# A change to a kernel

A Trainium2 kernel in Tile. Each change is traced through the code before it is run; then its result is given, and at the end why.

## The inputs

From the reference program:

~~~python
D_MODEL = 1024
BATCH = 1
SEQ = 512
DEPTH = 2
HEAD_DIM = 64
N_SLOTS = D_MODEL // HEAD_DIM
SB_HEADS = N_SLOTS // 2
SB_WIDTH = SB_HEADS * HEAD_DIM
DIFF_HEADS = N_SLOTS // 4
DIFF_VDIM = 2 * HEAD_DIM
DIFF_WIDTH = DIFF_HEADS * DIFF_VDIM
DIFF_QK_WIDTH = DIFF_HEADS * 2 * HEAD_DIM
EVEN_IN = 3 * SB_WIDTH + 2 * DIFF_QK_WIDTH + DIFF_WIDTH
DIL_HEADS = N_SLOTS
ODD_IN = 3 * DIL_HEADS * HEAD_DIM
DIL_BRANCHES = ((128, 1), (512, 4), (2048, 16))
W_MAX = 2048
Q_BLOCK = 128
NUM_BUCKETS = 32
MAX_DISTANCE = 128
D_FF = 4 * D_MODEL
PLE_DIM = 256
N_EVEN = (DEPTH + 1) // 2
N_ODD = DEPTH // 2
NORM_EPS = 1e-6
SUBLN_EPS = 1e-5
NEG = -1e30
kernel_name = "hybrid_stickbreak_diff_dilated_trunk"
_drawn_inputs = setup_inputs
def setup_inputs(seed: int = 0) -> dict:
    key = jax.random.key(seed)
    ks = jax.random.split(key, 24)
    nrm = jax.random.normal
    f32 = jnp.float32
    D = D_MODEL
    return {
        "x": nrm(ks[0], (BATCH, SEQ, D), f32),
        "p": nrm(ks[1], (DEPTH, BATCH, SEQ, PLE_DIM), f32),
        "t5_table": 0.5 * nrm(ks[2], (NUM_BUCKETS, N_SLOTS), f32),
        "w_in_even": nrm(ks[3], (N_EVEN, D, EVEN_IN), f32) * D ** -0.5,
        "w_out_even": nrm(ks[4], (N_EVEN, SB_WIDTH + DIFF_WIDTH, D), f32) * (SB_WIDTH + DIFF_WIDTH) ** -0.5,
        "lambda_q1": 0.1 * nrm(ks[5], (N_EVEN, HEAD_DIM), f32),
        "lambda_k1": 0.1 * nrm(ks[6], (N_EVEN, HEAD_DIM), f32),
        "lambda_q2": 0.1 * nrm(ks[7], (N_EVEN, HEAD_DIM), f32),
        "lambda_k2": 0.1 * nrm(ks[8], (N_EVEN, HEAD_DIM), f32),
        "subln_g": 1.0 + 0.02 * nrm(ks[9], (N_EVEN, DIFF_VDIM), f32),
        "w_in_odd": nrm(ks[10], (N_ODD, D, ODD_IN), f32) * D ** -0.5,
        "w_out_odd": nrm(ks[11], (N_ODD, DIL_HEADS * HEAD_DIM, D), f32) * (DIL_HEADS * HEAD_DIM) ** -0.5,
        "norm_mix_g": 1.0 + 0.02 * nrm(ks[12], (DEPTH, D), f32),
        "norm_mlp_g": 1.0 + 0.02 * nrm(ks[13], (DEPTH, D), f32),
        "w_mlp_up": nrm(ks[14], (DEPTH, D, D_FF), f32) * D ** -0.5,
        "w_mlp_down": nrm(ks[15], (DEPTH, D_FF, D), f32) * D_FF ** -0.5,
        "norm_ple_g": 1.0 + 0.02 * nrm(ks[16], (DEPTH, D), f32),
        "w_ple_gate": nrm(ks[17], (DEPTH, D, D), f32) * D ** -0.5,
        "w_ple_proj": nrm(ks[18], (DEPTH, PLE_DIM, D), f32) * PLE_DIM ** -0.5,
        "final_norm_g": 1.0 + 0.02 * nrm(ks[19], (D,), f32),
    }
def setup_inputs(seed=0):
    import zlib
    import numpy as np
    out = dict(_drawn_inputs(seed))
    spreads = {}
    factors = {'lambda_q1': 8.0,
     'lambda_k2': 2.956,
     'subln_g': 5.209,
     'norm_mix_g': 2.82,
     'norm_mlp_g': 2.744,
     'norm_ple_g': 8.0,
     'final_norm_g': 2.841}
    for name, (base, spread) in spreads.items():
        noise = np.random.default_rng([zlib.crc32(name.encode()), seed]).standard_normal(out[name].shape)
        drawn = base * np.exp(spread * noise) if base else spread * noise
        out[name] = __import__('jax').numpy.asarray(drawn.astype(out[name].dtype))
    for name, factor in factors.items():
        out[name] = (out[name] * factor).astype(out[name].dtype)
    return out
~~~

## The kernel

This version passes the check below. Parts that the changes do not touch are left out, as marked.

~~~python
import math
from contextlib import ExitStack
from itertools import chain
import numpy as np
import concourse.bass as bass
import concourse.tile as tile
from concourse import mybir
from concourse.masks import make_identity
from concourse._compat import with_exitstack
F32 = mybir.dt.float32
F32R = mybir.dt.float32r
I32 = mybir.dt.int32
AF = mybir.ActivationFunctionType
ALU = mybir.AluOpType
AX = mybir.AxisListType
P = 128
D = 1024
S = 512
KT = D // P
QT = S // P
HD = 64
FF = 4 * D
PLE = 256
DEPTH = 2
NORM_EPS = 1e-6
SUBLN_EPS = 1e-5
LAMBDA_INIT = 0.8 - 0.6 * math.exp(-0.3 * 0)
BIG = 1e30
UL = 640
WARM = 10
PVLAG = 2
GROUPS = ((2, 3, 0, 1), (0, 1, 2, 3))
def _bucket(dist):
    n = np.maximum(dist, 0)
    nf = np.maximum(n, 1).astype(np.float32)
    large = 16 + (np.log(nf / np.float32(16)) / np.float32(math.log(8.0)) * np.float32(16)).astype(np.int32)
    return np.where(n < 16, n, np.minimum(large, 31))
# ... lines 38 to 57 left out
):
    nc = tc.nc
    uid = [0]
    def nm(s):
        uid[0] += 1
        return f"{s}_{uid[0]}"
    cpool = ctx.enter_context(tc.tile_pool(name="cpool", bufs=1))
    dpool = ctx.enter_context(tc.tile_pool(name="dpool", bufs=1, space=bass.MemoryType.DRAM))
    wpool = ctx.enter_context(tc.tile_pool(name="wpool", bufs=2))
    apool = ctx.enter_context(tc.tile_pool(name="apool", bufs=8))
    spool = ctx.enter_context(tc.tile_pool(name="spool", bufs=8))
    psum = ctx.enter_context(tc.tile_pool(name="psum", bufs=2, space=bass.MemoryType.PSUM))
    def const(shape, name, dtype=F32):
        return cpool.tile(shape, dtype, tag=name, name=name)
    T_BUFS = {"e": 5, "tmp": 1, "tmp2": 3}
    mix = []
    def t2k(tag, pool=None, dtype=F32):
        return (pool or (mix[0] if tag in ("tmp", "tmp2") else spool)).tile([P, S], dtype, tag=tag, name=nm(tag), bufs=T_BUFS.get(tag, 2))
    def col(name="c"):
        return spool.tile([P, 1], F32, tag="col", name=nm(name), bufs=24)
    PS_BUFS = {"mm": 2, "sc": 2, "tp": 2, "pv": 2}
    def ps(tag):
        return psum.tile([P, S], F32, tag=tag, name=nm(tag), bufs=PS_BUFS[tag])
    wide = ["mm", "mm", "sc", "sc", "tp", "tp", "pv", "pv"]
    wide_i = [0]
    def ps_wide():
        t = ps(wide[wide_i[0] % 8])
        wide_i[0] += 1
        return t
    lo_eng = [nc.gpsimd]
    def wload(src):
        raw = wpool.tile([P, src.shape[-1]], F32, tag="raw", name=nm("raw"), bufs=2)
        nc.sync.dma_start(raw, src)
        return raw
    def wsplit(raw, i, nk, n, pool=None):
        bufs = 3 if pool is None else 4
        hi = (pool or wpool).tile([P, nk, n], F32R, tag="wh", name=nm("wh"), bufs=bufs)
        lo = (pool or wpool).tile([P, nk, n], F32R, tag="wl", name=nm("wl"), bufs=bufs)
        src = raw[:, i * nk * n:(i + 1) * nk * n].rearrange("p (k c) -> p k c", k=nk)
        nc.scalar.activation(hi, src, AF.Copy)
        if lo_eng[0] is nc.gpsimd:
            for x in range(2):
                kx = slice(x * nk // 2, (x + 1) * nk // 2)
                nc.gpsimd.tensor_tensor(lo[:, kx], src[:, kx], hi[:, kx].bitcast(F32), op=ALU.subtract)
        else:
            nc.vector.tensor_tensor(lo, src, hi.bitcast(F32), op=ALU.subtract)
        return hi, lo
    def block(src, nk, n):
        raw = wload(src)
        return [wsplit(raw, i, nk, n) for i in range(src.shape[-1] // (nk * n))]
    warm_end = []
    def mm3(acc, lh, ll, rh, rl, start, stop):
        mm = nc.tensor.matmul(acc, lh, rh, start=start, stop=False)
        if warm_end:
            order(mm.ins, warm_end.pop())
        nc.tensor.matmul(acc, lh, rl, start=False, stop=False)
        nc.tensor.matmul(acc, ll, rh, start=False, stop=stop)
    def lin(acc, wh, wl, ahl, k0, nk, start=True, stop=True):
        for k in range(nk):
            ah, al = ahl[k0 + k]
            mm3(acc, wh[:, k], wl[:, k], ah, al, start and k == 0, stop and k == nk - 1)
    def lin_units(accs, ws, ahl, k0, nk, outer):
        pairs = [(i, k) for k in range(nk) for i in range(len(accs))] if outer else \
            [(i, k) for i in range(len(accs)) for k in range(nk)]
        for i, k in pairs:
            ah, al = ahl[k0 + k]
            mm3(accs[i], ws[i][0][:, k], ws[i][1][:, k], ah, al, k == 0, k == nk - 1)
            yield 2.0
    def run(units):
        for _ in units:
            pass
    LEAD = 8.0
    def interleave(units, total, steps):
        spent, at = -LEAD, 0
        for cost in units:
            spent += cost
            while at < len(steps) and at * (total - LEAD) < spent * len(steps):
                steps[at]()
                at += 1
        for step in steps[at:]:
            step()
    last_split = []
    def split_tile(src, scale=None, bufs=8):
        hi = apool.tile([P, S], F32R, tag="hi", name=nm("hi"), bufs=bufs)
        lo = apool.tile([P, S], F32R, tag="lo", name=nm("lo"), bufs=bufs)
        if scale is None:
            nc.scalar.activation(hi, src, AF.Copy)
            nc.vector.tensor_tensor(lo, src, hi.bitcast(F32), op=ALU.subtract)
        else:
            last_split[:] = [nc.scalar.activation(hi, src, AF.Copy, scale=scale).ins]
            nc.vector.scalar_tensor_tensor(lo, src, scale, hi.bitcast(F32), op0=ALU.mult, op1=ALU.subtract)
        return hi, lo
    ident = const([P, P], "ident")
    make_identity(nc, ident)
    ones_d = t2k("e")[:, 0:P]
    nc.vector.memset(ones_d, 1.0 / D)
    ones_r = const([P, P], "ones_r", F32R)
    nc.vector.tensor_copy(ones_r, ones_d)
    eps_n = const([P, 1], "eps_n")
    nc.vector.memset(eps_n, NORM_EPS)
    eps_s = const([P, 1], "eps_s")
    nc.vector.memset(eps_s, SUBLN_EPS)
    mask = t2k("e")[:, 0:P]
    nc.gpsimd.memset(mask, 0.0)
    nc.gpsimd.affine_select(
        out=mask, in_=mask, compare_op=ALU.is_gt, fill=-BIG, base=0,
        pattern=[[-1, P]], channel_multiplier=1,
    )
    sbmask = const([P, P], "sbmask", F32R)
    nc.vector.tensor_copy(sbmask, mask)
    ident_r = const([P, P], "ident_r", F32R)
    nc.vector.tensor_copy(ident_r, ident)
    def rsqrt(y, t, mean, eps, eps_t, scale=1.0, tables=None):
        ln = nc.scalar.activation(y, mean, AF.Ln, bias=eps_t, scale=scale)
        if tables is not None:
            order(ln.ins, tables)
        nc.scalar.activation(y, y, AF.Exp, scale=-0.5)
        nc.vector.tensor_tensor(t, y, y, op=ALU.mult)
        nc.vector.scalar_tensor_tensor(t, mean, eps / scale, t, op0=ALU.add, op1=ALU.mult)
        nc.vector.scalar_tensor_tensor(y, t, 3.0 / scale, y, op0=ALU.subtract, op1=ALU.mult)
    def use_tables(after):
        ins = nc.scalar.preload_act_table_set("natural_log_exp_and_others").ins
        for a in after:
            order(ins, a)
        return ins
    def order(later, earlier):
        tc.add_manual_dep(
            later, earlier.name,
            mybir.DependencyInfo(mybir.DependencyClass.NoSync, mybir.DependencyReason.DATA),
            reason="activation tables")
    class Norm:
        def __init__(self, kind, layer):
            self.kind, self.layer, self.hl, self.acc = kind, layer, {}, None
        def done(self, k, stats=True, dma=None):
            self.hl[k] = split_tile(h[k], gcol(self.kind, self.layer, k))
            if stats:
                self.stats(k, dma=dma)
        def stats(self, k, after=(), dma=None):
            sq = dma if dma is not None and self.acc is not None else t2k("e" if self.acc else "rstd")
            act = nc.scalar.activation(sq, h[k], AF.Square)
            for a in after:
                order(act.ins, a)
            if self.acc is None:
                self.acc = sq
            elif dma is not None:
                nc.gpsimd.dma_start(self.acc, sq, accum_op=ALU.add)
            else:
                nc.vector.tensor_tensor(self.acc, self.acc, sq, op=ALU.add)
        def finish(self, tables=None):
            mp = ps("tp")
            hi, lo = t2k("e", dtype=F32R), t2k("e", dtype=F32R)
            nc.scalar.activation(hi, self.acc, AF.Copy)
            nc.vector.tensor_tensor(lo, self.acc, hi.bitcast(F32), op=ALU.subtract)
            nc.tensor.matmul(mp, ones_r, hi, start=True, stop=False)
            nc.tensor.matmul(mp, ones_r, lo, start=False, stop=True)
            rsqrt(self.acc, t2k("e"), mp, NORM_EPS, eps_n, tables=tables)
            return self.acc
        def parts(self):
            return [self.hl[k] for k in range(KT)]
    def newton(y, x, t):
        nc.vector.tensor_tensor(t, y, y, op=ALU.mult)
        nc.vector.scalar_tensor_tensor(t, t, -0.5, x, op0=ALU.mult, op1=ALU.mult)
        nc.vector.scalar_tensor_tensor(y, t, 1.5, y, op0=ALU.add, op1=ALU.mult)
    def rsqrt_cols(dst, x, t):
        nc.vector.tensor_scalar(dst.bitcast(I32), x.bitcast(I32), 1, None, op0=ALU.arith_shift_right)
        nc.vector.tensor_scalar(
            dst.bitcast(I32), dst.bitcast(I32), -1, 0x5F3759DF, op0=ALU.mult, op1=ALU.add)
        for _ in range(3):
            newton(dst, x, t)
    def tok_cols(rstd):
        rp = ps("tp")
        for t in range(QT):
            nc.tensor.transpose(rp[:, t * P:(t + 1) * P], rstd[:, t * P:(t + 1) * P], ident)
        rc = spool.tile([P, QT], F32, tag="rcol", name=nm("rcol"), bufs=2)
        nc.vector.tensor_scalar(rc, rp.rearrange("p (t c) -> p t c", c=P)[:, :, 0], -0.5, None, op0=ALU.mult)
        return rc
    h = [const([P, S], f"h{k}") for k in range(KT)]
    gcols = const([P, 49], "gcols")
    gsub = const([P, 1], "gsub")
    neglam = const([P, 1], "neglam")
    def gcol(kind, layer, k):
        j = 16 * kind + 8 * layer + k
        return gcols[:, j:j + 1]
# ... lines 241 to 245 left out
    raw0 = wpool.tile([P, 2 * KT * P], F32, tag="raw", name=nm("raw"), bufs=2)
    raw0v = raw0.rearrange("p (i k c) -> p i k c", i=2, k=KT)
    src0 = w_in[0, 0].rearrange("p (i k c) -> p i k c", i=2, k=KT)
    blk0 = [tuple(wpool.tile([P, KT, P], F32R, tag=t, name=nm(t), bufs=3) for t in ("wh", "wl")) for _ in range(2)]
# ... lines 250 to 256 left out
        norm.done(k, stats=False)
# ... lines 258 to 262 left out
    urow = dpool.tile([2, 16, UL], F32, tag="urow", name="urow")
    def prepare():
        a, b, c, d = (mix[0].tile([P, S], F32, tag="bias", name=nm("prep"), bufs=4) for _ in range(4))
# ... lines 266 to 289 left out
    pjd = dpool.tile([DEPTH, KT, P, S], F32, tag="pjd", name="pjd")
    def ple_units(layer):
        raw = wpool.tile([P, 2 * KT * P], F32, tag="raw", name=nm("raw"), bufs=2)
# ... lines 293 to 295 left out
        for c in range(2):
            wh, wl = wsplit(raw, c, 2, 512)
            for i in range(4):
# ... lines 299 to 306 left out
                t = mix[0].tile([P, S], F32, tag="bias", name=nm("pjt"), bufs=4) if i % 2 else t2k("tmp2")
                nc.scalar.activation(t, acc, AF.Copy)
                nc.sync.dma_start(pjd[layer, 4 * c + i], t)
    KLB = 2
    kl_i = [0]
    def mixer(layer, norm, nxt):
        st = ExitStack()
        mpool = st.enter_context(tc.tile_pool(name=f"mpool{layer}", bufs=2))
        mix[:] = [mpool]
        klz = [[mpool.tile([P, S], F32R, tag=f"klz{s}{x}", name=nm("klz"), bufs=1) for x in range(KLB)]
# ... lines 317 to 320 left out
        NSLOT = 13
        pth = [mpool.tile([P, NSLOT, P], F32R, tag=f"pth{i}", name=nm("pth"), bufs=1) for i in range(2)]
        ptl = [mpool.tile([P, NSLOT, P], F32R, tag=f"ptl{i}", name=nm("ptl"), bufs=1) for i in range(2)]
# ... lines 324 to 328 left out
        def statistics():
            if not layer:
                for k in range(KT):
                    norm.stats(k, last_split)
            stat["rstd"] = norm.finish(use_tables(sig_tail) if layer else None)
        nblk = [0]
        def next_block():
            nblk[0] += 1
            return w_in[layer, nblk[0] - 1]
        first = []
        lead_in = ["sc", "sc", "mm", "mm", "pv", "tp"]
        oT = [mpool.tile([P, S], F32, tag=f"o{k}", name=nm("o"), bufs=1) for k in range(KT)]
        def project(g, cur):
# ... lines 342 to 344 left out
            v = mpool.tile([P, QT, 512], F32R, tag="v", name=nm("v"), bufs=2)
# ... lines 346 to 363 left out
            def evacuate_values(t, acc):
                sc = stat["rcol"][:, t:t + 1]
                if kind == "diff":
                    src = acc
                    vh, vl = v[:, t, 0:256], v[:, t, 256:512]
                else:
                    src = acc.rearrange("p (a c) -> p a c", a=4)
                    vv = v[:, t, :].rearrange("p (a b c) -> p a b c", a=4, b=2)
                    vh, vl = vv[:, :, 0, :], vv[:, :, 1, :]
                nc.scalar.activation(vh, src, AF.Copy, scale=sc)
                nc.vector.scalar_tensor_tensor(vl, src, sc, vh.bitcast(F32), op0=ALU.mult, op1=ALU.subtract)
            heads = []
            def queries_keys():
                qscale = -0.5 * HD ** -0.5 if kind == "sb" else 0.5 * HD ** -0.5
                qk, waiting = [], []
                for isq in (True, False):
# ... lines 380 to 390 left out
                    for i, acc in enumerate(accs):
                        yield from lin_units([acc], [blk[i]], ahl, 0, KT, False)
                        if waiting:
                            statistics()
                            for x, held in enumerate(waiting):
                                evacuate(True, x, held, qk, qscale)
                            waiting = []
                        evacuate(isq, i, acc, qk, qscale)
            def evacuate(isq, i, acc, qk, qscale):
# ... lines 400 to 403 left out
                if isq:
                    qq = []
                    for a, b in ((lower, upper), (upper, lower)):
                        q = mpool.tile([P, S], F32R, tag="qq", name=nm("qq"), bufs=5)
# ... lines 408 to 411 left out
                else:
                    for s, (a, b) in enumerate(((lower, upper), (upper, lower))):
                        kl = klz[s][kl_i[0] % KLB]
                        kh = mpool.tile([P, S], F32R, tag="kh", name=nm("kh"), bufs=5)
# ... lines 416 to 424 left out
            else:
                yield from values()
                yield from queries_keys()
        def scores(hd, i, masked=False):
            q, kh, kl = hd
            n = max(256, P * (i + 1))
            sp = ps("sc")
            qs = slice(i * P, (i + 1) * P)
            nc.tensor.matmul(sp[:, 0:n], q[:, qs], kh[:, 0:n], start=True, stop=False)
            nc.tensor.matmul(sp[:, 0:n], q[:, qs], kl[:, 0:n], start=False, stop=not masked)
            if masked:
                nc.tensor.matmul(sp[:, qs], ident_r, sbmask, start=False, stop=True)
            return sp
        def load_bias(slot):
            bt = mpool.tile([P, S], F32, tag="bias", name=nm("bias"), bufs=4)
            src = bass.AP(tensor=urow.tensor, offset=urow.offset + (layer * 16 + slot) * UL + 1, ap=[[1, P], [1, S]])
            nc.sync.dma_start(bt, src)
            return bt
        def soft(hd, bt, i, s):
            n = P * (i + 1)
            sp = scores(hd, i)
            e = t2k("e")
            mn = col("mn")
            nc.vector.tensor_tensor_reduce(
                e[:, 0:n], sp[:, 0:n], bt[:, 0:n][:, ::-1], op0=ALU.add, op1=ALU.min,
                scale=1.0, scalar=3e38, accum_out=mn)
            nc.scalar.activation(e[:, 0:n], e[:, 0:n], AF.Exp, scale=-1.0, bias=mn, accum_out=s)
            return e
        def transpose(e, i):
            tp = ps("tp")
            for j in range(i + 1):
                nc.tensor.transpose(tp[:, j * P:(j + 1) * P], e[:, j * P:(j + 1) * P], ident)
            return tp
        def transposed(tp, i, pt):
            n = P * (i + 1)
            src = tp[:, 0:n].rearrange("p (j c) -> p j c", c=P)
            dh = pth[pt][:, i:i + 3 * i + 1:3, :]
            dl = ptl[pt][:, i:i + 3 * i + 1:3, :]
            nc.scalar.activation(dh, src, AF.Copy)
            nc.vector.tensor_tensor(dl, src, dh.bitcast(F32), op=ALU.subtract)
        def pv(parts):
            op = ps("pv")
            nmm = len(parts) * QT
            c = 0
            for j in range(QT):
                s0, q0 = (11, 256) if j == 3 else (4 * j, P * j)
                for stat, pt in parts:
                    mov = pt[:, s0:3 * j + 4, :].rearrange("p a b -> p (a b)")
                    nc.tensor.matmul(op[:, q0:S], stat(j), mov, start=c == 0, stop=c == nmm - 1)
                    c += 1
            return op
        def attend(g, kind, v, heads):
            LAG = 3
# ... lines 478 to 481 left out
            def weights(x, i, evict):
                n = P * (i + 1)
                if kind == "diff":
# ... lines 485 to 487 left out
                    s, r = (spool.tile([P, 2], F32, tag="cols", name=nm("cols"), bufs=12) for _ in range(2))
# ... lines 489 to 515 left out
                return e
            def combine(x):
                hi, lo = pth[pts[x]], ptl[pts[x]]
                if kind == "diff":
                    vh = lambda j: v[:, j, P * x:P * x + P]
                    vl = lambda j: v[:, j, 256 + P * x:256 + P * x + P]
                    op = pv([(vh, hi), (vh, lo), (vl, hi)])
                    o = oT[2 * g + x]
                    nc.scalar.activation(o, op, AF.Copy)
                    return
                vs = lambda j: v[:, j, P * x:P * x + P]
                op = pv([(vs, hi), (vs, lo)])
                a = slice(64 * (x % 2), 64 * (x % 2) + 64)
                b = slice(64 - 64 * (x % 2), 128 - 64 * (x % 2))
                o = oT[2 * g + x // 2]
                nc.scalar.activation(o[a], op[b], AF.Copy)
                nc.vector.tensor_tensor(o[a], op[a], o[a], op=ALU.add)
            def subnorm(x):
                o = oT[2 * g + x]
                hi, rs, lo = t2k("tmp2", dtype=F32R), t2k("tmp2"), t2k("tmp2", dtype=F32R)
                nc.scalar.activation(rs, o, AF.Square)
                nc.scalar.activation(hi, rs, AF.Copy)
                nc.vector.tensor_tensor(lo, rs, hi.bitcast(F32), op=ALU.subtract)
                mp = ps("pv")
                nc.tensor.matmul(mp, ones_r, hi, start=True, stop=False)
                nc.tensor.matmul(mp, ones_r, lo, start=False, stop=True)
                rsqrt(rs, t2k("tmp2"), mp, SUBLN_EPS, eps_s, scale=float(D // P))
                nc.vector.scalar_tensor_tensor(o, o, gsub, rs, op0=ALU.mult, op1=ALU.mult)
            def step(n):
# ... lines 545 to 553 left out
                m = n - LAG - PVLAG
                if m >= 0 and m % QT == QT - 1 and m // QT < nh:
                    combine(m // QT)
                m -= 2
                if kind == "diff" and m >= 0 and m % QT == QT - 1 and m // QT < nh:
                    subnorm(m // QT)
            return [(lambda n=n: step(n)) for n in range(QT * nh + LAG + PVLAG + 2 * (kind == "diff"))]
        groups = GROUPS[layer]
        tiles = [2 * g + d for g in groups for d in range(2)]
        ohl = []
        def spread(units, every):
            for x, cost in enumerate(units):
                if x % every == 0 and len(ohl) < 6:
                    ohl.append(split_tile(oT[tiles[len(ohl)]]))
                yield cost
        def out_first():
            for c in range(4):
                blk = block(w_outa[layer, c], 6, P)
                accs = [ps("mm") for _ in range(2)]
                for k, i in [(k, i) for k in range(6) for i in range(2)] if c == 0 else \
                        [(k, i) for i in range(2) for k in range(6)]:
                    if k == len(ohl):
                        ohl.append(split_tile(oT[tiles[k]]))
                    mm3(accs[i], blk[i][0][:, k], blk[i][1][:, k], *ohl[k], k == 0, k == 5)
                    yield 2.0
                    if k == 5:
                        nc.vector.tensor_tensor(h[2 * c + i], h[2 * c + i], accs[i], op=ALU.add)
        cur = []
        run(project(groups[0], cur))
        for n, g in enumerate(groups[1:]):
            steps = attend(*cur)
            cur = []
            if layer == 0 and n == 2:
                interleave(chain(ple_units(0), project(g, cur)), 132.0, steps)
            else:
# ... lines 589 to 593 left out
        ohl += [split_tile(oT[k]) for k in tiles[6:8]]
        for c, (wh, wl) in enumerate(block(w_outb[layer], 2, 512)):
            for i in range(4):
                acc = ps_wide()
                cs = slice(i * P, (i + 1) * P)
                lin(acc, wh[:, :, cs], wl[:, :, cs], ohl, 6, 2)
                nc.vector.tensor_tensor(h[4 * c + i], h[4 * c + i], acc, op=ALU.add)
                nxt.done(4 * c + i)
        st.close()
    HW = S // 2
    T1, B11, T3, B21, B22, T2, T4 = range(7)
    def mlp(layer, fpool, norm, nxt):
        ahl = norm.parts()
        rstd = []
        NCH = 4
        sides = [[fpool.tile([P, S], F32, tag=f"side{x}{c}", name=nm("side"), bufs=1) for x in range(2)] for c in range(4)]
        hidden, spare, low = {}, [], []
        def up(ch, c):
            blk = block(w_up[layer, 4 * ch + c], KT, P)
            accs = [ps_wide() for _ in range(2)]
            run(lin_units(accs, blk, ahl, 0, KT, ch == 0 and c == 0))
            if not rstd:
                rstd.append(norm.finish(use_tables(sig_tail) if layer == 0 else None))
            u = fpool.tile([P, 7, HW], F32, tag="u", name=nm("u"), bufs=1)
            uh = fpool.tile([P, 7, HW], F32R, tag="uh", name=nm("uh"), bufs=5)
            ul = fpool.tile([P, 7, HW], F32R, tag="ul", name=nm("ul"), bufs=5)
            for i, acc in enumerate(accs):
                ui = u[:, B11 + 2 * i:B11 + 2 * i + 2].rearrange("p a c -> p (a c)")
                nc.vector.scalar_tensor_tensor(ui, acc, 0.0, rstd[0], op0=ALU.max, op1=ALU.mult)
                nc.scalar.activation(ui, ui, AF.Square, scale=0.5)
            nc.vector.tensor_tensor(
                u[:, T1:T3 + 1:2], u[:, B11:B22 + 1:3], u[:, T3:T3 + 1].to_broadcast([P, 2, HW]), op=ALU.subtract)
            nc.vector.scalar_tensor_tensor(
                u[:, T2], u[:, T1], -1.0, u[:, B22], op0=ALU.mult, op1=ALU.subtract)
            nc.vector.scalar_tensor_tensor(
                u[:, T4], u[:, T2], -1.0, u[:, B21], op0=ALU.mult, op1=ALU.subtract)
            nc.scalar.activation(uh, u, AF.Copy)
            nc.vector.tensor_tensor(ul, u, uh.bitcast(F32), op=ALU.subtract)
            hidden[ch, c] = (uh, ul)
        def down(ch, c):
            src = w_down[layer, 4 * ch + c]
            raw = wload(src)
            rv = raw.rearrange("p (s k c) -> p s (k c)", s=4, k=4)
            A12, A22, A21, A11 = range(4)
            last = ch == NCH - 1
            if last and c % 2:
                s13 = fpool.tile([P, 7, HW], F32, tag="u", name=nm("u"), bufs=1)[:, 0:4].rearrange("p (s a) c -> p s (a c)", s=2)
            else:
                s13 = fpool.tile([P, 2, S], F32, tag="s13", name=nm("s13"), bufs=1)
            s24 = fpool.tile([P, 2, S], F32, tag="s24", name=nm("s24"), bufs=1)
            if last:
                sv = src.rearrange("p (s c) -> p s c", s=4)
                for x in range(2):
                    nc.sync.dma_start(s13[:, x], sv[:, A21])
                nc.gpsimd.dma_start(s13, sv[:, A22:A11 + 1:2], accum_op=ALU.add)
            else:
                nc.vector.tensor_tensor(s13[:, 0], rv[:, A21], rv[:, A22], op=ALU.add)
                nc.vector.tensor_tensor(s13[:, 1], rv[:, A21], rv[:, A11], op=ALU.add)
            nc.vector.tensor_tensor(s24[:, 0], s13[:, 0], rv[:, A11], op=ALU.add)
            nc.vector.tensor_tensor(s24[:, 1], s24[:, 0], rv[:, A12], op=ALU.add)
            def split(src):
                n = src.shape[1]
                if n == 2:
                    hi, lo = (wpool.tile([P, 2, 4, P], F32R, tag=t, name=nm(t), bufs=3) for t in ("wh", "wl"))
                else:
                    hi, lo = (t2k("e", dtype=F32R).rearrange("p (s k c) -> p s k c", s=1, k=4) for _ in range(2))
                src = src.rearrange("p s (k c) -> p s k c", k=4)
                nc.scalar.activation(hi, src, AF.Copy)
                low[:] = [nc.vector.tensor_tensor(lo, src, hi.bitcast(F32), op=ALU.subtract).ins]
                return hi, lo
            us = [hidden[ch, k] for k in range(4)]
            banks = [ps_wide() for _ in range(4)]
            def product(bank, half, w, x, t, start, stop):
                wh, wl = w
                acc = banks[bank][:, half * HW:half * HW + HW]
                for k, (uh, ul) in enumerate(us):
                    mm3(acc, wh[:, x, k], wl[:, x, k], uh[:, t], ul[:, t], start and k == 0, stop and k == 3)
            if last and c < 3:
                if c < 2:
                    spare.append(fpool.tile([P, 7 * HW], F32, tag=("uh", "ul")[c], name=nm("stage"), bufs=5))
                stage = [spare[c % 2], 0]
            def collect(dst, src, sign=1.0):
                t = stage[0][:, stage[1]:stage[1] + src.shape[-1]]
                stage[1] += src.shape[-1]
                nc.scalar.activation(t, src, AF.Copy, scale=sign)
                nc.gpsimd.dma_start(dst, t, accum_op=ALU.add)
            def total(x, bank):
                if ch == 0:
                    nc.scalar.activation(sides[c][x], banks[bank], AF.Copy)
                elif not last:
                    nc.vector.tensor_tensor(sides[c][x], sides[c][x], banks[bank], op=ALU.add)
                elif c < 3:
                    collect(sides[c][x], banks[bank])
            w13, w24, w11 = split(s13), split(s24), split(rv[:, A11:A11 + 1])
            product(0, 0, w13, 0, T1, True, False)
            product(0, 1, w24, 0, T2, False, True)
            total(0, 0)
            product(1, 0, w13, 1, T3, True, False)
            product(1, 1, w11, 0, B11, False, True)
            total(1, 1)
            if last and c == 3:
                combine(c, banks[:2], t2k("e"))
            product(2, 1, w24, 1, B22, True, False)
            w = split(rv[:, A12:A22 + 1])
            product(2, 0, w, 0, B21, False, True)
            if last and c:
                finished(c - 1)
            if last and c < 2:
                collect(h[2 * c], banks[2])
            else:
                nc.vector.tensor_tensor(h[2 * c], h[2 * c], banks[2], op=ALU.add)
            if last and c == 3:
                nxt.done(2 * c)
            product(3, 0, w, 1, T4, True, True)
            if last and c < 2:
                collect(h[2 * c + 1][:, 0:HW], banks[3][:, 0:HW], -1.0)
            else:
                nc.vector.tensor_tensor(h[2 * c + 1][:, 0:HW], h[2 * c + 1][:, 0:HW], banks[3][:, 0:HW], op=ALU.subtract)
            if last and c == 3:
                nxt.done(2 * c + 1)
        def combine(c, banks, t):
            left, right = slice(0, HW), slice(HW, S)
            (s1t1, s2t2), (s3t3, a11b11) = ((x[:, left], x[:, right]) for x in banks)
            h11, h12, h21, h22 = (h[2 * c + i][:, x] for i in range(2) for x in (left, right))
            a, x = t[:, left], t[:, right]
            nc.scalar.activation(a, a11b11, AF.Copy)
            for dst, y, z, op in ((h11, h11, a, ALU.add), (x, a, s2t2, ALU.add), (h12, h12, x, ALU.add), (h12, h12, s1t1, ALU.add),
                                  (x, x, s3t3, ALU.add), (h21, h21, x, ALU.subtract), (x, x, s1t1, ALU.add),
                                  (h22, h22, x, ALU.subtract)):
                nc.vector.tensor_tensor(dst, y, z, op=op)
        def finished(c):
            side_sums(c, low)
            for i in range(2):
                nxt.done(2 * c + i, dma=sides[c][i] if c < 2 else None)
        def side_sums(c, after=()):
            left, right = slice(0, HW), slice(HW, S)
            (s1t1, s2t2), (s3t3, a11b11) = ((x[:, left], x[:, right]) for x in sides[c])
            h11, h12, h21, h22 = (h[2 * c + i][:, x] for i in range(2) for x in (left, right))
            for dst, x, op in ((h11, a11b11, ALU.add), (s2t2, a11b11, ALU.add), (h12, s2t2, ALU.add), (s3t3, s2t2, ALU.add),
                               (h21, s3t3, ALU.subtract), (h12, s1t1, ALU.add), (s3t3, s1t1, ALU.add),
                               (h22, s3t3, ALU.subtract)):
                ins = nc.vector.tensor_tensor(dst, dst, x, op=op).ins
                for a in after:
                    order(ins, a)
        for c in range(4):
            up(0, c)
        for ch in range(1, NCH):
            up(ch, 0)
            for c in range(4):
                down(ch - 1, c)
            for c in range(1, 4):
                up(ch, c)
        side_sums(3)
        for c in range(4):
            down(NCH - 1, c)
    def ple_proj(layer, pool):
        pj = []
        for i in range(KT):
            t = pool.tile([P, S], F32, tag=f"pj{i}", name=nm("pj"), bufs=1)
            nc.sync.dma_start(t, pjd[layer, i])
            pj.append(t)
        return pj
    def ple_t(layer, fpool, pj, norm, nxt):
        ahl = norm.parts()
        for c in range(4):
            blk = block(w_gate[layer, c], KT, P)
            accs = [ps_wide() for _ in range(2)]
            run(lin_units(accs, blk, ahl, 0, KT, c == 0))
            if c == 0:
                rstd = norm.finish()
            for i, acc in enumerate(accs):
                k = 2 * c + i
                gt = t2k("gt", fpool)
                nc.vector.tensor_tensor(gt, acc, rstd, op=ALU.mult)
                sg = nc.scalar.activation(gt, gt, AF.Sigmoid, scale=-0.5)
                sig_tail[:] = [sg.ins]
                nc.vector.tensor_tensor(gt, gt, pj[k], op=ALU.mult)
                nc.vector.tensor_tensor(h[k], h[k], gt, op=ALU.add)
                nxt.done(k)
    def ple_final(layer, fpool, pj, norm):
        gb = fpool.tile([P, D], F32, tag="gb", name=nm("gb"), bufs=1)
        nc.sync.dma_start(gb, bass.AP(tensor=final_norm_g.tensor, offset=final_norm_g.offset, ap=[[0, P], [1, D]]))
        ahl = norm.parts()
        hk = []
        for t in range(QT):
            ht = fpool.tile([P, D], F32, tag=f"ht{t}", name=nm("ht"), bufs=1)
            for c in range(2):
                tp = ps("tp")
                for k in range(4):
                    nc.tensor.transpose(tp[:, k * P:(k + 1) * P], h[4 * c + k][:, t * P:(t + 1) * P], ident)
                nc.vector.tensor_copy(ht[:, 512 * c:512 * c + 512], tp)
            hk.append(ht)
        ssq = [fpool.tile([P, 3], F32, tag=f"ssq{t}", name=nm("ssq"), bufs=1) for t in range(QT)]
        done = []
        def finish(t, r, after=()):
            cp = nc.scalar.activation(hk[t][:, 0:512], hk[t][:, 0:512], AF.Copy, scale=r)
            nc.sync.dma_start(out[0, t * P:(t + 1) * P, 0:512], hk[t][:, 0:512])
            sc = nc.vector.scalar_tensor_tensor(
                hk[t][:, 512:1024], hk[t][:, 512:1024], r, gb[:, 512:1024], op0=ALU.mult, op1=ALU.mult)
            if after:
                order(cp.ins, after[0].ins)
                order(sc.ins, after[1].ins)
            nc.sync.dma_start(out[0, t * P:(t + 1) * P, 512:1024], hk[t][:, 512:1024])
        for c in range(2):
            gw = []
            for half in range(2):
                raw = wload(w_gate[layer, 2 * c + half])
                for b in range(2):
                    gw.append(wsplit(raw, b, 2, 512, pool=fpool))
            parts = [[(0, 512)]] * QT if c == 0 else [[(0, 512)]] * (QT - 1) + [[(0, 256), (256, 256)]]
            accs = [[ps_wide() for _ in pt] for pt in parts]
            def contract(t, b, i):
                tk = slice(t * P, (t + 1) * P)
                c0, n = parts[t][i]
                wh, wl = gw[b]
                for k in range(2):
                    ah, al = ahl[2 * b + k]
                    mm3(accs[t][i][:, 0:n], ah[:, tk], al[:, tk], wh[:, k, c0:c0 + n], wl[:, k, c0:c0 + n],
                        b == 0 and k == 0, b == 3 and k == 1)
            if c == 0:
                for b in range(4):
# ... lines 815 to 818 left out
            for t in range(QT):
# ... lines 820 to 833 left out
                m, r, w = (spool.tile([P, 1], F32, tag="fin", name=nm("fin"), bufs=6) for _ in range(3))
# ... lines 835 to 837 left out
                if last:
# ... lines 839 to 841 left out
                    ex = nc.scalar.activation(r, r, AF.Exp, scale=-0.5)
                    nc.vector.scalar_tensor_tensor(m, sq[:, 2:3], 1.0 / D, m, op0=ALU.mult, op1=ALU.add)
                    newton(r, m, w)
                else:
                    rsqrt_cols(r, m, w)
                done.append((t, r))
                if t < QT - 2:
                    finish(*done.pop())
        for t, r in done[::-1]:
            finish(t, r, () if t == QT - 1 else (ex, ad))
    sig_tail = []
    for layer in range(DEPTH):
# ... lines 854 to 856 left out
        with tc.tile_pool(name=f"fpool{layer}", bufs=1) as fpool:
            mlp(layer, fpool, n_mlp, n_ple)
        with tc.tile_pool(name=f"gpool{layer}", bufs=1) as gpool:
            pj = ple_proj(layer, gpool)
# ... lines 861 to 865 left out
        lo_eng[0] = nc.gpsimd
def _pack(w, rows, c0, n, subs, split_rows=False):
    t = np.stack([w[r * P:(r + 1) * P, c0:c0 + n] for r in rows], axis=1)
    if split_rows:
        t = t.reshape(P, subs, len(rows) // subs, n)
    else:
        t = t.reshape(P, len(rows), subs, n // subs).transpose(0, 2, 1, 3)
    return t.reshape(P, -1)
def _pack4(w, r0, c0):
    t = w[r0 * P:(r0 + 8) * P, c0:c0 + 2 * P].reshape(4, 2, P, 2, P)
    return np.stack([t[:, j, :, i].transpose(1, 0, 2) for i, j in ((0, 1), (1, 1), (1, 0), (0, 0))], axis=1).reshape(P, -1)
def _feeds(a):
    tiles = [[2 * g + d for g in gs for d in range(2)] for gs in GROUPS]
    all8 = range(KT)
    w_in = []
    for layer, w in enumerate((a["w_in_even"][0], a["w_in_odd"][0])):
        blocks = []
        for j, g in enumerate(GROUPS[layer]):
            if layer:
                q, k, v = 256 * g, D + 256 * g, 2 * D + 256 * g
            elif g < 2:
                q, k, v = 256 * g, 512 + 256 * g, 1024 + 256 * g
            else:
                q, k, v = 1536 + 256 * (g - 2), 2048 + 256 * (g - 2), 2560 + 256 * (g - 2)
            qk = [_pack(w, all8, c, 256, 2) for c in (q, k)]
            vv = [_pack(w, all8, v, 256, 2, True)]
            blocks += vv + qk if j else qk + vv
        w_in.append(blocks)
    w_out = (a["w_out_even"][0], a["w_out_odd"][0])
    up, down, gate, proj = (a[n] for n in ("w_mlp_up", "w_mlp_down", "w_ple_gate", "w_ple_proj"))
    layers = range(DEPTH)
    gs = [a[n].reshape(DEPTH * KT, P) for n in ("norm_mix_g", "norm_mlp_g", "norm_ple_g")] + [a["subln_g"]]
    onehot, offs = _consts()
    feeds = {
        "xT": a["x"][0].T.reshape(KT, P, S),
        "pT": a["p"][:, 0].transpose(0, 2, 1).reshape(DEPTH, 2, P, S),
        "gvec": np.concatenate(gs, axis=0).T,
        "t5_table": a["t5_table"],
        "lambdas": np.concatenate([a[n] for n in ("lambda_q1", "lambda_q2", "lambda_k1", "lambda_k2")], axis=0),
        "w_in": np.array(w_in),
        "w_outa": np.array([[_pack(w_out[l], tiles[l][:6], 256 * c, 256, 2) for c in range(4)] for l in layers]),
        "w_outb": np.array([_pack(w_out[l], tiles[l][6:], 0, D, 2) for l in layers]),
        "w_up": np.array([[_pack(up[l], all8, 256 * c, 256, 2) for c in range(16)] for l in layers]),
        "w_down": np.array([[_pack4(down[l], 8 * ch, 256 * c) for ch in range(4) for c in range(4)] for l in layers]),
        "w_gate": np.array([[_pack(gate[0], all8, 256 * c, 256, 2) for c in range(4)],
                            [_pack(gate[1], range(4 * hf, 4 * hf + 4), 512 * c, 512, 2, True)
                             for c in range(2) for hf in range(2)]]),
        "w_proj": np.array([_pack(proj[l], range(2), 0, D, 2) for l in layers]),
        "final_norm_g": a["final_norm_g"],
        "onehot": onehot,
        "offs": offs,
    }
    return {n: np.ascontiguousarray(v) for n, v in feeds.items()}
_OUTS = [((1, S, D), "float32")]
def kernel(**inputs):
    import concourse.bacc as _bacc
    import concourse.tile as _tile
    from concourse.bass_utils import run_bass_kernel_spmd as _run
    nc = _bacc.Bacc("TRN2", target_bir_lowering=False, num_devices=1)
    arrays, args = {}, []
    for name, a in _feeds({n: np.asarray(v) for n, v in inputs.items()}).items():
        arrays[f"in_{name}_dram"] = a
        args.append(nc.dram_tensor(f"in_{name}_dram", a.shape, mybir.dt.from_np(a.dtype), kind="ExternalInput").ap())
    for i, (shape, dtype) in enumerate(_OUTS):
        dt = mybir.dt.from_np(np.dtype(dtype))
        args.append(nc.dram_tensor(f"out_{i}_dram", shape, dt, kind="ExternalOutput").ap())
    with _tile.TileContext(nc) as tc:
# ... lines 933 to 936 left out
~~~

## The check

Each version is built for the chip and then run in the instruction-level simulator with its race detector on. The run must end, and the outputs must be finite and agree with the reference within bounds. A version can fail by a data race, a semaphore race, a deadlock, NaN or inf, wrong values, a read of memory that it has not written, or a refusal by the build. The simulator fills memory that was never written with NaN and refuses most reads of bytes that still belong to an earlier tile. Tile gives a tile its slot at its first write; tiles of one tag take their slots in the order in which the code first writes them, while other ready work may be reordered; a deadlock over slots is found when the kernel is built.

## Change 1, to the kernel above

~~~diff
--- before.py
+++ after.py
@@ -163,9 +163,9 @@
         out=mask, in_=mask, compare_op=ALU.is_gt, fill=-BIG, base=0,
         pattern=[[-1, P]], channel_multiplier=1,
     )
-    sbmask = const([P, P], "sbmask", F32R)
+    masks = const([P, 2 * P], "masks", F32R)
+    ident_r, sbmask = masks[:, 0:P], masks[:, P:2 * P]
     nc.vector.tensor_copy(sbmask, mask)
-    ident_r = const([P, P], "ident_r", F32R)
     nc.vector.tensor_copy(ident_r, ident)
     def rsqrt(y, t, mean, eps, eps_t, scale=1.0, tables=None):
         ln = nc.scalar.activation(y, mean, AF.Ln, bias=eps_t, scale=scale)
@@ -607,7 +607,7 @@
         rstd = []
         NCH = 4
         sides = [[fpool.tile([P, S], F32, tag=f"side{x}{c}", name=nm("side"), bufs=1) for x in range(2)] for c in range(4)]
-        hidden, spare, low = {}, [], []
+        hidden, spare, stages, b12, low = {}, [], [], [], []
         def up(ch, c):
             blk = block(w_up[layer, 4 * ch + c], KT, P)
             accs = [ps_wide() for _ in range(2)]
@@ -615,12 +615,23 @@
             if not rstd:
                 rstd.append(norm.finish(use_tables(sig_tail) if layer == 0 else None))
             u = fpool.tile([P, 7, HW], F32, tag="u", name=nm("u"), bufs=1)
+            if ch == NCH - 1:
+                if c == 0:
+                    b12.append((fpool.tile([P, HW], F32R, tag="b12", name=nm("b12"), bufs=1), masks))
+                else:
+                    if c == 1:
+                        spare.append(fpool.tile([P, 7, HW], F32R, tag="uh", name=nm("spare"), bufs=5))
+                    b12.append((spare[0][:, 2 * c - 2], spare[0][:, 2 * c - 1]))
             uh = fpool.tile([P, 7, HW], F32R, tag="uh", name=nm("uh"), bufs=5)
             ul = fpool.tile([P, 7, HW], F32R, tag="ul", name=nm("ul"), bufs=5)
             for i, acc in enumerate(accs):
                 ui = u[:, B11 + 2 * i:B11 + 2 * i + 2].rearrange("p a c -> p (a c)")
                 nc.vector.scalar_tensor_tensor(ui, acc, 0.0, rstd[0], op0=ALU.max, op1=ALU.mult)
                 nc.scalar.activation(ui, ui, AF.Square, scale=0.5)
+            if ch == NCH - 1:
+                hi, lo = b12[c]
+                nc.scalar.activation(hi, u[:, T3], AF.Copy)
+                nc.vector.tensor_tensor(lo, u[:, T3], hi.bitcast(F32), op=ALU.subtract)
             nc.vector.tensor_tensor(
                 u[:, T1:T3 + 1:2], u[:, B11:B22 + 1:3], u[:, T3:T3 + 1].to_broadcast([P, 2, HW]), op=ALU.subtract)
             nc.vector.scalar_tensor_tensor(
@@ -636,10 +647,7 @@
             rv = raw.rearrange("p (s k c) -> p s (k c)", s=4, k=4)
             A12, A22, A21, A11 = range(4)
             last = ch == NCH - 1
-            if last and c % 2:
-                s13 = fpool.tile([P, 7, HW], F32, tag="u", name=nm("u"), bufs=1)[:, 0:4].rearrange("p (s a) c -> p s (a c)", s=2)
-            else:
-                s13 = fpool.tile([P, 2, S], F32, tag="s13", name=nm("s13"), bufs=1)
+            s13 = fpool.tile([P, 2, S], F32, tag="s13", name=nm("s13"), bufs=1)
             s24 = fpool.tile([P, 2, S], F32, tag="s24", name=nm("s24"), bufs=1)
             if last:
                 sv = src.rearrange("p (s c) -> p s c", s=4)
@@ -663,15 +671,16 @@
                 return hi, lo
             us = [hidden[ch, k] for k in range(4)]
             banks = [ps_wide() for _ in range(4)]
-            def product(bank, half, w, x, t, start, stop):
+            def product(bank, half, w, x, t, start, stop, ks=range(4)):
                 wh, wl = w
                 acc = banks[bank][:, half * HW:half * HW + HW]
-                for k, (uh, ul) in enumerate(us):
+                for k in ks:
+                    uh, ul = us[k]
                     mm3(acc, wh[:, x, k], wl[:, x, k], uh[:, t], ul[:, t], start and k == 0, stop and k == 3)
-            if last and c < 3:
+            if last:
                 if c < 2:
-                    spare.append(fpool.tile([P, 7 * HW], F32, tag=("uh", "ul")[c], name=nm("stage"), bufs=5))
-                stage = [spare[c % 2], 0]
+                    stages.append(fpool.tile([P, 7 * HW], F32, tag=("ul", "u")[c], name=nm("stage"), bufs=(5, 1)[c]))
+                stage = [stages[c % 2], 0]
             def collect(dst, src, sign=1.0):
                 t = stage[0][:, stage[1]:stage[1] + src.shape[-1]]
                 stage[1] += src.shape[-1]
@@ -682,45 +691,42 @@
                     nc.scalar.activation(sides[c][x], banks[bank], AF.Copy)
                 elif not last:
                     nc.vector.tensor_tensor(sides[c][x], sides[c][x], banks[bank], op=ALU.add)
-                elif c < 3:
+                else:
                     collect(sides[c][x], banks[bank])
             w13, w24, w11 = split(s13), split(s24), split(rv[:, A11:A11 + 1])
-            product(0, 0, w13, 0, T1, True, False)
-            product(0, 1, w24, 0, T2, False, True)
+            for ks in ((0, 1, 2), (3,)) if last and c == 0 else (range(4),):
+                product(0, 0, w13, 0, T1, True, False, ks)
+                product(0, 1, w24, 0, T2, False, True, ks)
+                product(1, 0, w13, 1, T3, True, False, ks)
+                product(1, 1, w11, 0, B11, False, True, ks)
             total(0, 0)
-            product(1, 0, w13, 1, T3, True, False)
-            product(1, 1, w11, 0, B11, False, True)
             total(1, 1)
-            if last and c == 3:
-                combine(c, banks[:2], t2k("e"))
             product(2, 1, w24, 1, B22, True, False)
             w = split(rv[:, A12:A22 + 1])
             product(2, 0, w, 0, B21, False, True)
+            nc.vector.tensor_tensor(h[2 * c], h[2 * c], banks[2], op=ALU.add)
+            product(3, 0, w, 1, T4, True, True)
+            nc.vector.tensor_tensor(h[2 * c + 1][:, 0:HW], h[2 * c + 1][:, 0:HW], banks[3][:, 0:HW], op=ALU.subtract)
             if last and c:
                 finished(c - 1)
-            if last and c < 2:
-                collect(h[2 * c], banks[2])
-            else:
-                nc.vector.tensor_tensor(h[2 * c], h[2 * c], banks[2], op=ALU.add)
-            if last and c == 3:
-                nxt.done(2 * c)
-            product(3, 0, w, 1, T4, True, True)
-            if last and c < 2:
-                collect(h[2 * c + 1][:, 0:HW], banks[3][:, 0:HW], -1.0)
-            else:
-                nc.vector.tensor_tensor(h[2 * c + 1][:, 0:HW], h[2 * c + 1][:, 0:HW], banks[3][:, 0:HW], op=ALU.subtract)
-            if last and c == 3:
-                nxt.done(2 * c + 1)
-        def combine(c, banks, t):
-            left, right = slice(0, HW), slice(HW, S)
-            (s1t1, s2t2), (s3t3, a11b11) = ((x[:, left], x[:, right]) for x in banks)
-            h11, h12, h21, h22 = (h[2 * c + i][:, x] for i in range(2) for x in (left, right))
-            a, x = t[:, left], t[:, right]
-            nc.scalar.activation(a, a11b11, AF.Copy)
-            for dst, y, z, op in ((h11, h11, a, ALU.add), (x, a, s2t2, ALU.add), (h12, h12, x, ALU.add), (h12, h12, s1t1, ALU.add),
-                                  (x, x, s3t3, ALU.add), (h21, h21, x, ALU.subtract), (x, x, s1t1, ALU.add),
-                                  (h22, h22, x, ALU.subtract)):
-                nc.vector.tensor_tensor(dst, y, z, op=op)
+        def down_last(c):
+            blk = block(w_down[layer, 4 * (NCH - 1) + c], KT, P)
+            low.clear()
+            finished(c - 1)
+            for i, (wh, wl) in enumerate(blk):
+                acc = ps_wide()
+                for m in range(4):
+                    uh, ul = hidden[NCH - 1, m]
+                    bh, bl = b12[m]
+                    for r, rows in enumerate((((acc[:, 0:HW], uh[:, B11], ul[:, B11]), (acc[:, HW:S], bh, bl)),
+                                              ((acc, *(x[:, B21:B22 + 1].rearrange("p a c -> p (a c)") for x in (uh, ul))),))):
+                        k = 2 * m + r
+                        for lh, x in ((wh, 1), (wh, 2), (wl, 1)):
+                            for row in rows:
+                                nc.tensor.matmul(row[0], lh[:, k], row[x], start=k == 0 and x == 1 and lh is wh and row is rows[0],
+                                                 stop=k == KT - 1 and lh is wl)
+                nc.vector.tensor_tensor(h[2 * c + i], h[2 * c + i], acc, op=ALU.add)
+                nxt.done(2 * c + i)
         def finished(c):
             side_sums(c, low)
             for i in range(2):
@@ -744,8 +750,10 @@
             for c in range(1, 4):
                 up(ch, c)
         side_sums(3)
-        for c in range(4):
+        for c in range(3):
             down(NCH - 1, c)
+        down_last(3)
+        wide_i[0] = 0
     def ple_proj(layer, pool):
         pj = []
         for i in range(KT):
@@ -906,7 +914,8 @@
         "w_outa": np.array([[_pack(w_out[l], tiles[l][:6], 256 * c, 256, 2) for c in range(4)] for l in layers]),
         "w_outb": np.array([_pack(w_out[l], tiles[l][6:], 0, D, 2) for l in layers]),
         "w_up": np.array([[_pack(up[l], all8, 256 * c, 256, 2) for c in range(16)] for l in layers]),
-        "w_down": np.array([[_pack4(down[l], 8 * ch, 256 * c) for ch in range(4) for c in range(4)] for l in layers]),
+        "w_down": np.array([[_pack(down[l], range(8 * ch, 8 * ch + 8), 256 * c, 256, 2) if (ch, c) == (3, 3) else
+                             _pack4(down[l], 8 * ch, 256 * c) for ch in range(4) for c in range(4)] for l in layers]),
         "w_gate": np.array([[_pack(gate[0], all8, 256 * c, 256, 2) for c in range(4)],
                             [_pack(gate[1], range(4 * hf, 4 * hf + 4), 512 * c, 512, 2, True)
                              for c in range(2) for hf in range(2)]]),
~~~

### Trace

1. Hunks in order.
   - `sbmask` and `ident_r` become halves of one `[P, 2P]` F32R constant `masks`.
   - `mlp` gains the lists `stages` and `b12`.
   - `up` at `ch == 3` saves the B12 quarter as a hi/lo pair, in a new fpool tag `b12` plus `masks`, or in a `spare` tile of tag `uh`.
   - `down` always uses tag `s13`. `product` takes `ks`. Staging tiles move to tags `ul` and `u`. `total` collects by DMA for every last-chunk call. The order of products, h updates and `finished` changes. The mlp `combine` goes.
   - `down_last(3)` does a plain product for the last column block, and `wide_i[0] = 0` follows.
   - `_feeds` packs entry (3, 3) of `w_down` with `_pack`.

2. `masks` as constants. `nc.vector.tensor_copy(sbmask, mask)` writes columns 128..255 and the `ident_r` copy writes 0..127, both before any mixer. The reader is `nc.tensor.matmul(sp[:, qs], ident_r, sbmask, ...)`, under `masked`. Both operands stay `[128, 128]` and F32R.

3. Does overwriting `masks` in layer 0 spoil layer 1? `up(3, 0)` puts the B12 low part there. The printed layer 1 path through `soft` calls `scores(hd, i)` with `masked=False`. The masked caller sits in the partly omitted `weights`. `qscale` singles out kind `"sb"`, and `_feeds` gives the stick-breaking layout only to groups 0 and 1 of layer 0. No printed line reads `ident_r` or `sbmask` in layer 1, and unseen lines are not guessed at.

4. Saved values. Acc 0 goes to `u[:, 1:3]`, so `u[:, T3]` (index 2) first holds the right token half of hidden tile 2c, which is B12. The added lines `nc.scalar.activation(hi, u[:, T3], AF.Copy)` and the subtraction come before the `tensor_tensor` that overwrites indices 0 and 2. That later write is a WAR on both reads, and it is tracked. Shapes: hi `[128, 256]`, lo = `masks` `[128, 256]`. For c = 1, 2, 3 the spare rows are (0,1), (2,3), (4,5), all below 7. Every pair is written before `down_last`.

5. Slots of tag `uh`, bufs 5. `up(3, 0)` takes the fifth slot beside the four of chunk 2. All `down(2, c)` calls follow, which free four. `up(3, 1)` then first-writes `spare` and next `uh`; `up(3, 2)` and `up(3, 3)` take two more. Live: four `uh` plus `spare`, five in all. The first writes match the code order, because the B12 copy comes before `nc.scalar.activation(uh, u, AF.Copy)`.

6. Slots of `ul` and `u`. Four `ul` tiles are live in the last chunk, and `stages[0]` takes the fifth. `stages[1]` has tag `u`, bufs 1, and is first written in `down(3, 1)`, after the last `u` tile was read in `up(3, 3)`. No later `u` tile exists. Each collect pair uses 2 × 512 = 1024 of 1792 columns. `down(3, 2)` rewrites `stages[0]` from offset 0, and the scalar write must wait for the earlier DMA reads of the same bytes, a tracked WAR. No cycle appears.

7. Space in fpool, bytes per partition: sides 16384, u 7168, uh 35840, ul 35840, s13 4096, s24 4096, b12 1024, total 104448. The printed cpool tiles: ident 512, ones_r 512, masks 1024, h 16384, and small columns at 32-byte padding 352, total 18784. wpool: 16384 + 24576 = 40960. apool: 32768. spool: e 10240, rstd 4096, small tags padded 768 + 384 + 64 + 192, total 15744. The sum is 212704 against about 212,800 (about 208 KiB). That leaves about 100 bytes, with the padding counted. The limit in the Trainium skill's SBUF page is given as about 208 KiB, so this is tight and carries a residual risk from tags in omitted lines. The printed figures fit.

8. Products in `down(3, 0)`. The first trip has `ks = (0, 1, 2)`: `product(0, 0, ...)` starts at k = 0 and clears the bank's bits, then bank 0's right half overwrites where bits are clear. Bank 1 does the same. The second trip has `ks = (3,)`: `start and k == 0` is false, so all halves accumulate, and the right halves stop. `total(0, 0)` and `total(1, 1)` come after both trips. Other calls run `range(4)` once. Bank 2 still starts with half 1 and finishes with half 0, as the printed flags say. Bank 3 has one group in its left half only, and only `banks[3][:, 0:HW]` is read.

9. Weight slots. `w13`, `w24` and the later `w` use the three `wh`/`wl` slots; `w11` uses two of the five `e` slots. `w11` is read before `finished` asks for an `e` square, so five are enough.

10. `finished(c - 1)` after both h updates. `low` holds the subtraction of `w`'s split, earlier on the same vector queue, so the NoSync edges point backwards. `side_sums(0)` reads `sides[0]` after its accumulating DMAs, through tracked dependencies. `h[2c]` now receives vector adds instead of DMA adds, and `nxt.done` for block c comes only at the next call. In `down_last`, `low.clear()` leaves `after` empty and `finished(2)` covers h[4] and h[5]. The first `done(0)` sets `self.acc`; the later DMA forms see it set.

11. Is h[6], h[7] complete? `side_sums(3)` adds chunks 0..2 from `sides[3]` before the last downs. `down_last(3)` adds the whole of chunk 3. The removed `combine` did that part of the work and is not called in `mlp` any more.

12. `down_last` weights. `_pack(down, range(24, 32), 768, 256, 2)` yields `[P, 2, 8, 128]`, 2048 columns, the same size as `_pack4`. `block(..., KT, P)` takes i = 0, 1 as output tiles 6 and 7 with k = hidden tile 24 + k. `k = 2 * m + r` pairs tile 2m with B11 and B12, and tile 2m + 1 with B21 and B22. `uh` keeps B11, B21 and B22 unchanged by the T computations.

13. PSUM flags there. At k = 0 the first matmul, left half, with `wh` and `x == 1`, starts. The Trainium skill's PSUM page says `first_mm` clears the whole 2 KiB bank's bits, so the right half's first matmul overwrites. From then on both accumulate. At k = 1 the row is the full 512 columns, one bank, and accumulates in both halves. Only k = 7 with `wl` stops, on the full bank. Each k has three products: hi·hi, hi·lo, lo·hi.
    Could the right half be issued before the start matmul? Its operands `bh`/`masks` and the left's `uh` were all read or ready long before, since `down(3, 0..2)` consumed `hidden`, and both share `wh`. Nothing makes the right half ready first.

14. Bank rotation. Per mlp: ups 32, fifteen downs 60, `down_last` 2, sum 94, which is 6 mod 8. `down_last` begins at 92, index 4, and uses the two `tp` slots one after the other, each evacuated by the vector add. The reset gives index 0 for the gate stage, as 96 would have. `norm.finish` there takes `tp` while its accumulators are `mm`.

15. Weighing. No certain fault was found. The riskiest new access is `masks` reused as the B12 low part. The printed lines that close it are the write in `up(3, 0)` before `down_last`, and `scores(hd, i)` without `masked` in `soft`. The next risk is the SBUF total, with about 100 bytes left. Values, slots and flags agree with the algebra, so a pass is forecast, with a build refusal over space as the main alternative.

Verdict before the run: it passes the check (chance of passing: 84 in 100).

### Result

The version passed the check. It also gave the right result on a Trainium2 chip.

## Why change 1 passed

A near version deadlocked:

~~~text
DeadlockException: Deadlock detected!
Tile tp_2258_12594 (needed by I-12599, InstMatmult from kernel.py::211) is waiting for a slot of tag 'tp' of pool 'psum' (bufs=2); all of that tag's slots are held by tp_2254_12542, tp_2255_12543.
If the tiles on a line above must be live at the same time, raise bufs= for their tag or give some of them another tag.
  line 939, in kernel: with _tile.TileContext(nc) as tc:
~~~

From that version to this one:

~~~diff
--- before.py
+++ after.py
@@ -608,5 +608,5 @@
         NCH = 4
         sides = [[fpool.tile([P, S], F32, tag=f"side{x}{c}", name=nm("side"), bufs=1) for x in range(2)] for c in range(4)]
-        hidden, spare, b12, low = {}, [], [], []
+        hidden, spare, stages, b12, low = {}, [], [], [], []
         def up(ch, c):
             blk = block(w_up[layer, 4 * ch + c], KT, P)
@@ -621,6 +621,6 @@
                 else:
                     if c == 1:
-                        spare.extend(fpool.tile([P, 7, HW], F32R, tag=t, name=nm("spare"), bufs=5) for t in ("uh", "ul"))
-                    b12.append(tuple(t[:, c - 1] for t in spare))
+                        spare.append(fpool.tile([P, 7, HW], F32R, tag="uh", name=nm("spare"), bufs=5))
+                    b12.append((spare[0][:, 2 * c - 2], spare[0][:, 2 * c - 1]))
             uh = fpool.tile([P, 7, HW], F32R, tag="uh", name=nm("uh"), bufs=5)
             ul = fpool.tile([P, 7, HW], F32R, tag="ul", name=nm("ul"), bufs=5)
@@ -679,6 +679,7 @@
                     mm3(acc, wh[:, x, k], wl[:, x, k], uh[:, t], ul[:, t], start and k == 0, stop and k == 3)
             if last:
-                stage = [fpool.tile([P, 7 * HW], F32, tag="u", name=nm("u"), bufs=1) if c == 2 else
-                         spare[c][:, 3:7].rearrange("p a c -> p (a c)").bitcast(F32), 0]
+                if c < 2:
+                    stages.append(fpool.tile([P, 7 * HW], F32, tag=("ul", "u")[c], name=nm("stage"), bufs=(5, 1)[c]))
+                stage = [stages[c % 2], 0]
             def collect(dst, src, sign=1.0):
                 t = stage[0][:, stage[1]:stage[1] + src.shape[-1]]
@@ -712,4 +713,5 @@
             blk = block(w_down[layer, 4 * (NCH - 1) + c], KT, P)
             low.clear()
+            finished(c - 1)
             for i, (wh, wl) in enumerate(blk):
                 acc = ps_wide()
@@ -752,5 +754,5 @@
             down(NCH - 1, c)
         down_last(3)
-        finished(2)
+        wide_i[0] = 0
     def ple_proj(layer, pool):
         pj = []
~~~

The weakest place is the PSUM rotation behind `ps_wide`. Each `mlp` used to take 96 tiles (32 in `up`, 64 in `down`), a multiple of 8. With `down_last` it takes 32 + 60 + 2 = 94. `wide_i[0] = 0` after `down_last(3)` restores the phase.

The near version lacks that reset. By the printed calls, layer 0 takes 8 (`w_outb`) + 94 + 8 (gate) = 110, and layer 1 adds 8 + 94, reaching 212, which is 4 mod 8. The four accumulators of `ple_final` at `c == 0` are then `tp`, `tp`, `pv`, `pv`.

The message fits: the holders are `tp_2254_12542` and `tp_2255_12543`, two name numbers (2256, 2257) fit the `pv` pair, and the waiting tile is `tp_2258_12594`. Its matmul is at kernel.py::211, which counts to the first `ones_r` matmul of `Norm.finish`. The accumulators likely wait for the column scale that `finish` yields, and `finish` needs a third `tp` slot; its call in `ple_final` is left out.

With the reset the four are `mm`, `mm`, `sc`, `sc`, and `tp` stays free. The kernel before the change had 8 + 96 + 8 + 8 + 96 = 216, also phase 0. The rule, that a tile needs a free slot among `bufs=2`, comes from the message.

The trace in hindsight. The forecast was right. Step 14 decided it: it counted 94, found 6 mod 8 and saw that the reset gives 0. It tested only accumulators that are `mm`, the two of `ple_t`. It did not carry the count through layer 1 to 212, nor reach the four accumulators of `ple_final`, where the missing reset fails. The totals of steps 7 and 14 recount to 212704 and 94.

Step 3 rested on left-out lines (`weights`), and the result settles that layer 1 is not harmed by the overwritten `masks`. The pass also settles the space doubt of step 7 for the build, and the `uh`, `ul` and `u` slot counts of steps 5 and 6.

To carry over. When a change alters how many tiles a shared rotating PSUM counter hands out, carry the count modulo the rotation through all layers, and check each later place that holds several of those tiles while a helper asks for a fixed tag.
